# A change to a kernel

A Trainium2 kernel in raw Bass. Each change is traced through the code before it is run; then its result is given, and at the end why.

## The inputs

From the reference program:

~~~python
D_MODEL = 1024
BATCH = 1
SEQ = 256
DEPTH = 2
GRID_W = 64
CTX_LEN = 256
HEAD_DIM = 64
ATT_Q_HEADS = 8
ATT_KV_HEADS = 2
ATT_WINDOW = 128
ATT_BLOCK = 128
RET_HEADS = 4
RET_CHUNK = 128
RET_K_SCALE = HEAD_DIM ** -0.5
CONV_CH = 256
CONV_WIDTH = 31
ROPE_BASE = 10000.0
ROPE_FREQS = HEAD_DIM // 4
D_ATT = ATT_Q_HEADS * HEAD_DIM
D_RET = RET_HEADS * HEAD_DIM
D_MIX = D_ATT + D_RET + CONV_CH
ATT_KV_W = ATT_KV_HEADS * HEAD_DIM
C_ATT_K = 0
C_ATT_V = C_ATT_K + ATT_KV_W
C_RET_K = C_ATT_V + ATT_KV_W
C_RET_V = C_RET_K + D_RET
KV_COLS = C_RET_V + D_RET
C_ATT_Q = KV_COLS
C_RET_Q = C_ATT_Q + D_ATT
C_RET_G = C_RET_Q + D_RET
C_CONV = C_RET_G + D_RET
IN_COLS = C_CONV + 2 * CONV_CH
D_FF = 2816
N_EXPERTS = 8
TOP_K = 2
D_FF_EXPERT = 3584
N_DENSE = (DEPTH + 1) // 2
N_MOE = DEPTH // 2
EPS = 1e-6
NEG_INF = -1e30
kernel_name = 'hybrid_parallel_heads_dit_block'
~~~

The reference program's inputs, by name, type and shape:

~~~text
x: float32 [1, 256, 1024]
c: float32 [1, 1024]
ctx: float32 [1, 256, 1024]
c_ctx: float32 [1024]
ada_w: float32 [2, 1024, 6144]
ada_b: float32 [2, 6144]
norm1_w: float32 [2, 1024]
norm2_w: float32 [2, 1024]
w_in: float32 [2, 1024, 2304]
w_out: float32 [2, 1024, 1024]
q_norm_w: float32 [2, 64]
k_norm_w: float32 [2, 64]
attn_sink: float32 [2, 8]
ret_decay_f: float32 [2, 4]
ret_decay_b: float32 [2, 4]
ret_gn_w: float32 [2, 256]
conv_w: float32 [2, 31, 256]
conv_b: float32 [2, 256]
conv_ln_w: float32 [2, 256]
conv_ln_b: float32 [2, 256]
ffn_w_gate: float32 [1, 1024, 2816]
ffn_w_up: float32 [1, 1024, 2816]
ffn_w_down: float32 [1, 2816, 1024]
router_w: float32 [1, 1024, 8]
moe_w_gate: float32 [1, 8, 1024, 3584]
moe_w_up: float32 [1, 8, 1024, 3584]
moe_w_down: float32 [1, 8, 3584, 1024]
~~~

## The kernel

This version passes the check below. Parts that the changes do not touch are left out, as marked.

~~~python
from contextlib import ExitStack
import concourse.bass as bass
from concourse import mybir
ALU = mybir.AluOpType
ACT = mybir.ActivationFunctionType
AX = mybir.AxisListType
F32 = mybir.dt.float32
F32R = mybir.dt.float32r
I32 = mybir.dt.int32
P = 128
D_MODEL, SEQ, CTX_LEN, DEPTH = 1024, 256, 256, 2
HEAD_DIM, Q_HEADS, KV_HEADS, RET_HEADS = 64, 8, 2, 4
CONV_CH, CONV_WIDTH = 256, 31
D_FF, N_EXPERTS, D_FF_EXPERT = 2816, 8, 3584
GRID_W, ROPE_BASE, WINDOW = 64, 10000.0, 128
EPS = 1e-6
KT = D_MODEL // P
# ... lines 18 to 21 left out
SLICE = 512
ITEM = KT * SLICE // 2
RAW = 4
# ... lines 25 to 27 left out
FF_TILES = D_FF // P
EF_SLICES = D_FF_EXPERT // SLICE
PAIRS = N_EXPERTS // 2
SLICES = N_EXPERTS * EF_SLICES
ITEMS = 6 * SLICES
TURN_IN = 10
HALF_FF = FF_TILES // 2
ADA_SLICES = 6 * D_MODEL // SLICE
EARLY = 4
ADA_COLS = 2 * ADA_SLICES
COND_PAD = 30
# ... lines 39 to 46 stand in the diff
PRODUCT_TAPS = ((0, 0, 0, 0, 1, 2, 3, 4, 4, 4, 4, 4, 4, 1), (6, 6, 6, 6, 6, 1))
READOUT = (1, 1)
CONV_TURN = (14, 6)
CREDIT = 2
# ... lines 51 to 100 left out
def build(nc, io, place):
    ctx = ExitStack()
    with ctx:
        def sb(name, shape, dt=F32):
            return ctx.enter_context(nc.sbuf_tensor(name, shape, dt))
        def sem(name):
            return ctx.enter_context(nc.semaphore(name))
# ... lines 108 to 113 left out
        _, YS_t = phase(("gap_ys", TT * D_MODEL, F32), ("YS", 2 * D_MODEL, F32R))
# ... lines 115 to 117 left out
        ada = sb("ada", [P, 48, 2])
        scl = sb("scl", [P, 2, KT, 2])
        cload = sb("cload", [P, 2, KT])
        cond = sb("cond", [P, KT, 2 * COND_PAD + 2])
        biasr = sb("biasr", [2 * ADA_SLICES, SLICE])
# ... lines 123 to 155 left out
        top = sb("top", [P, 7, TT, N_EXPERTS])
        best = sb("best", [P, 8, TT])
        most = sb("most", [P, 2])
# ... lines 159 to 165 stand in the diff
        ident = table("identity")
        cos64 = table("cos").rearrange("p (t k) -> p t k", t=TT)
        sin64 = table("sin").rearrange("p (t a h f) -> p t a h f", t=TT, a=2, h=2)
        expo = table("exponents").rearrange("p (w d) -> p w d", d=2)
        KB = 256
        raw_t, parts_t = phase(("raw", 32 * KB, F32), ("parts", 64 * KB, F32R))
        row_t = [None] * 3
        for group, row_kb in ((0, 92), (1, 27), (2, 27)):
            _, row_t[group] = phase((f"gap_row{group}", row_kb * KB, F32), (f"row{group}", SLICE, F32))
        _, RT_t = phase(("gap_RT", 76 * KB, F32), ("RT", 8 * KB, F32))
        _, more0_t, _, more1_t = phase(("gap_more0", 104 * KB, F32), ("more0", 8 * KB, F32), ("gap_more1", 8 * KB, F32), ("more1", 8 * KB, F32))
        _, PT_t = phase(("gap_PT", 64 * KB, F32), ("PT", 8 * KB, F32))
        _, CA0_t = phase(("gap_CA0", 92 * KB, F32), ("CA0", 2 * KB, F32))
        _, distance_t = phase(("gap_distance", 80 * KB, F32), ("distance", 4 * KB, F32))
        CBW = SEQ + CONV_WIDTH - 1
        (_, AD_t, CB_t, AKT, _, decay_t, SC_t, gb, _, VW_t, hTr_t, proj_t, QK_t, RO_t, ST_t, mask_t) = phase(
# ... lines 182 to 185 left out
        _, heads_t, _, hTf_t, _, xn_t = phase(
# ... lines 187 to 190 left out
        _, SG_t, YG_t, _, HFr_t, HF_t = phase(
            ("gap_sg", 88 * KB, F32), ("SG", 4 * KB, F32), ("YG", 4 * KB, F32), ("gap_hfr", 32 * KB, F32),
            ("HFr", 44 * KB, F32R), ("HF", 4 * KB, F32))
        _, XEr_t, HTr_t, SA_t, ACC_t, xnr_t, HE_t, XF_t, SGE_t, GBX, PA0_t = phase(
# ... lines 195 to 197 left out
        _, xnx_t = phase(("gap_xnx", 24 * KB, F32), ("xnx", 8 * KB, F32))
        _, hx0_t, _, hx1_t = phase(("gap_hx0", 88 * KB, F32), ("hx0", 4 * KB, F32), ("gap_hx1", 80 * KB, F32), ("hx1", 4 * KB, F32))
        _, hxc_t = phase(("gap_hxc", 72 * KB, F32), ("hxc", 8 * KB, F32))
# ... lines 201 to 218 left out
        PT = PT_t[:, :].rearrange("p (b k) -> p b k", b=4)
        def ada_slot(r):
            t = raw[:, r, :] if r < RAW else (more0_t, more1_t)[r - RAW][:, :]
            return t.rearrange("p (k n) -> p k n", k=KT // 2)
# ... lines 223 to 226 left out
        QK = QK_t[:, :].rearrange("p (t h d) -> p t h d", t=NT, d=HEAD_DIM)
# ... lines 228 to 231 left out
        TMP = AD_t[:, 0:1280]
        AQT = heads_t[:, 0:2048].rearrange("p (r t n) -> p r t n", r=4, t=NT)
        RT = RT_t[:, :].rearrange("p (b t n) -> p b t n", b=4, t=NT)
# ... lines 235 to 244 left out
        YG = YG_t[:, :].rearrange("p (b n) -> p b n", b=2)
        HF = HF_t[:, :].rearrange("p (b n) -> p b n", b=2)
        HFr = HFr_t[:, :].rearrange("p (two f n) -> p two f n", two=2, f=HALF_FF)
        HFr_f = HFr_t[:, :].bitcast(F32).rearrange("p (two f n) -> p two f n", two=2, f=HALF_FF)
# ... lines 249 to 259 left out
        YS = YS_t[:, :].rearrange("p (two n) -> p two n", two=2)
        YS_f = YS_t[:, :].bitcast(F32).rearrange("p (two n) -> p two n", two=2)
        raw_loaded = [sem(f"raw_loaded{i}") for i in range(RAW + 2)]
        expert_loaded = [sem(f"expert_weights_loaded{i}") for i in range(WEIGHTS // LOAD)]
        hi_ready, lo_ready = sem("weights_high_ready"), sem("weights_low_ready")
# ... lines 265 to 270 stand in the diff
        mix_hi, mix_lo = sem("mix_high_ready"), sem("mix_low_ready")
        conv_full, conv_gone = sem("conv_bank_full"), sem("conv_bank_evacuated")
        product = sem("conv_product_ready")
# ... lines 274 to 281 left out
        small_in, bias_in, router_in = sem("small_in"), sem("bias_in"), sem("router_in")
# ... lines 283 to 316 left out
        v_step, a_step, p_step = sem("vector_step"), sem("scalar_step"), sem("gpsimd_step")
# ... lines 318 to 320 left out
            def after(s, n=1):
                seen[s] = seen.get(s, 0) + n
                eng.wait_ge(s, seen[s])
# ... lines 324 to 326 left out
            def step(ins):
                n[0] += 1
                ins.then_inc(s, 1)
                eng.wait_ge(s, n[0])
# ... lines 331 to 350 left out
        ff_split = [(0, 4), (4, 8), (8, HALF_FF)]
        order_in = []
        adas = []
        ADA_FIRST = [0, 2 * EARLY, 2 * EARLY + 2 * ADA_SLICES, 4 * ADA_SLICES]
# ... lines 355 to 357 left out
        def ada_item(layer, s, half, r):
            w = io["ada_w"][layer][:, s * SLICE:(s + 1) * SLICE].rearrange("(p k) n -> p k n", k=KT)
            k0, k1 = HALVES[half]
            order_in.append((True, len(adas)))
# ... lines 362 to 374 stand in the diff
            first["in", layer] = len(items)
            n = 0
            for a, b in IN_SLICES:
# ... lines 378 to 384 stand in the diff
                    split_item([cols(io["w_out"][layer], h * SLICE, (h + 1) * SLICE, k0, k1)],
                               k1 - k0, SLICE, n % 2, (n + layer) % 2)
                    n += 1
            if layer == 0:
                first["ffn"] = len(items)
                n = 0
                for p0 in range(0, FF_TILES, HALF_FF):
# ... lines 392 to 402 stand in the diff
        loads_before = [0] * (RAW + 2)
        split_loaded, ada_loaded = {}, {}
        for is_ada, n in order_in:
            r, more = (adas[n][3], 1) if is_ada else (items[n][3], len(items[n][0]))
            loads_before[r] += more
            (ada_loaded if is_ada else split_loaded)[n] = loads_before[r]
# ... lines 409 to 433 left out
        def _(pe):
# ... lines 435 to 468 left out
            def next_item():
                n = n_i[0]
                n_i[0] += 1
                _, k, width, _, s = items[n]
                pe.wait_ge(lo_ready, n + 1)
# ... lines 474 to 483 left out
            def keep_busy(out, n):
                for _ in range(n):
                    nc.tensor.matmul(out, ident, ident, start=True, stop=True)
            n_h = [0]
# ... lines 488 to 494 stand in the diff
                w = ada_slot(r)
                b = rows_bank[group]
                c0 = COND_PAD - 2 * s
                for j in range(KT // 2):
                    mm = nc.tensor.matmul(b[32 * j:32 * j + 32, :], cond[:, half * KT // 2 + j, c0:c0 + 32], w[:, j, :],
# ... lines 500 to 506 stand in the diff
                    out = OB[:, ADA_COLS * j + c0:ADA_COLS * j + c1]
# ... lines 508 to 513 stand in the diff
                    .then_inc(vectors_full, 1)
            def turn_normalized(streams, first_chunk=0, last_chunk=KT):
                if first_chunk == 0:
                    after(xn_ready, TT * len(streams))
# ... lines 518 to 562 left out
            def conv_slice(layer):
# ... lines 564 to 566 left out
                for ct in range(2):
                    for half in (1, 0):
                        if done:
                            pe.wait_ge(conv_gone, CONV_OUTS * layer + done)
# ... lines 571 to 573 left out
                        c0 = half * CONV_CH + ct * P
                        for k in range(KT):
# ... lines 576 to 582 left out
                            if k == KT - 1:
                                mm.then_inc(conv_full, 1)
# ... lines 585 to 673 left out
            def attention(layer):
# ... lines 675 to 677 left out
                pe.wait_ge(conv_gone, CONV_OUTS * (layer + 1))
# ... lines 679 to 703 left out
                last = len(its) // 2
                for m in range(last + 2):
# ... lines 706 to 722 left out
                    if m < last:
                        for _ in range(ADA_ITEMS[layer][m]):
# ... lines 725 to 743 left out
            def spread_gate(group, streams):
                for s in streams:
                    for half in range(2):
                        b = open_a()
                        for i in range(4):
                            c = group * KT + half * 4 + i
                            mm = nc.tensor.matmul(b[:, i * P:(i + 1) * P], ada[:, c, s:s + 1].broadcast_to([P, P]), ident,
                                                  start=True, stop=True)
# ... lines 752 to 758 stand in the diff
                    for k0, k1 in HALVES:
                        n, hi, lo = next_item()
                        for i, t in enumerate(tiles):
# ... lines 762 to 773 left out
                            if half == 0 and k0 == 0:
                                if i == 0:
                                    after(att_read)
# ... lines 777 to 783 stand in the diff
                                job[("gates", layer)] = d_a[0] - 1
                    last_use[n] = (v_full, n_v[0])
                    if layer:
# ... lines 787 to 848 left out
            def down_order(f0, f1, tiles):
                if f1 == HALF_FF:
                    return [(f, t) for t in tiles for f in range(f0, f1)]
                return [(f, t) for f in range(f0, f1) for t in tiles]
            def dense_ffn():
                first_hidden()
                for p0 in range(0, FF_TILES, HALF_FF):
                    for f in range(max(p0, 1), p0 + HALF_FF):
                        n, hi, lo = next_item()
                        for half in range(2):
                            b = open_a(("gate", f)) if half == 0 else open_v(("up", f))
                            c0 = half * P
                            for k in range(KT):
                                mm = three(b[:, :], (hi[:, k, c0:c0 + P], lo[:, k, c0:c0 + P]),
# ... lines 863 to 868 stand in the diff
                    if p0:
                        turn_vectors()
                    for half in range(2 if p0 == 0 else 1):
                        outs = [open_v() for _ in range(NT)]
                        for f0, f1 in ff_split:
# ... lines 874 to 879 stand in the diff
                                tok = slice(t * P, (t + 1) * P)
                                mm = three(outs[t][:, :], (HFr[:, 0, f, tok], HFr[:, 1, f, tok]),
                                           (hi[:, f - f0, :], lo[:, f - f0, :]), f == 0, f == HALF_FF - 1)
                                if f == HALF_FF - 1:
                                    mm.then_inc(v_full, 1)
                            if f1 < HALF_FF:
# ... lines 886 to 889 left out
                for s in range(2):
                    outs = [open_v() for _ in range(TT)]
                    for j, (f0, f1) in enumerate(ff_split):
# ... lines 893 to 895 left out
                        if s and f1 == HALF_FF:
                            turn_stream(0)
                        for f, t in down_order(f0, f1, range(TT)):
                            tok = slice((s * TT + t) * P, (s * TT + t + 1) * P)
                            mm = three(outs[t][:, :], (HFr[:, 0, f, tok], HFr[:, 1, f, tok]),
                                       (hi[:, f - f0, :], lo[:, f - f0, :]), f == 0, f == HALF_FF - 1)
                            if f == HALF_FF - 1:
                                mm.then_inc(v_full, 1)
                        if s and f1 < HALF_FF:
                            part_used(n, mm)
                    last_use[n] = (v_full, n_v[0])
            def routing():
# ... lines 908 to 927 left out
                nc.tensor.matmul(b[:, 0:8], table("before"), chosen[:, 0, :], start=True, stop=True)
                nc.tensor.matmul(b[:, 8:16], table("ones"), chosen[:, 0, :], start=True, stop=False)
                nc.tensor.matmul(b[:, 8:16], table("before"), chosen[:, 1, :], start=False, stop=True)
                nc.tensor.matmul(b[:, 16:24], table("ones"), chosen[:, 0, :], start=True, stop=False)
                nc.tensor.matmul(b[:, 16:24], table("ones"), chosen[:, 1, :], start=False, stop=True).then_inc(v_full, 1)
            def experts(part):
                G, U, Y, T, M = bank[0], bank[1], bank[2:4], bank[4:6], bank[6:8]
                s0 = part * SLICES
# ... lines 936 to 967 left out
                def weights(m):
                    pe.wait_ge(lo_ready, BASE + part * ITEMS + m + 1)
                    return [w.rearrange("p (k n) -> p k n", n=SLICE) for w in (high[:, m % PARTS, :], low[:, m % WEIGHTS, :])]
                def gate_or_up(g, n, b, half_used, full):
                    e = g // EF_SLICES
                    if g:
                        pe.wait_ge(gate_read if b is G else up_read, s0 + g)
# ... lines 975 to 983 left out
                def turn(g):
                    pe.wait_ge(up_read, s0 + g + 1)
                    if g >= 2:
                        pe.wait_ge(ht_ready, s0 + g - 1)
# ... lines 988 to 990 left out
                def down(g, n, halves=(0, 1), closing=False):
                    pe.wait_ge(ht_ready, s0 + g + 1)
# ... lines 993 to 1079 left out
        def _(sp):
            sp.dma_start(cload[:, 0, :], io["c"].rearrange("b (p k) -> (b p) k", k=KT)).then_inc(c_in, 16)
            sp.dma_start(cload[:, 1, :], io["c_ctx"].rearrange("(p k) -> p k", k=KT)).then_inc(c_in, 16)
            sp.dma_start(const[:, :], io["shape_tables"][:, 0:nconst]).then_inc(tables_in, 16)
            sp.dma_start(X[:, 0:TT, :], io["x"].rearrange("b (t p) n -> p (b t) n", p=P)).then_inc(x_in, 16)
            sp.dma_start(X[:, TT:NT, :], io["ctx"].rearrange("b (t p) n -> p (b t) n", p=P)).then_inc(x_in, 16)
            holder = [None] * (RAW + 2)
# ... lines 1087 to 1096 stand in the diff
                    continue
                srcs, k, width, _, _ = items[n]
                if n == first["ffn"] + 2:
                    sp.wait_ge(act_mix, 1)
                dst = raw[:, s, 0:k * width].rearrange("p (k n) -> p k n", k=k)
                part_w = width // len(srcs)
                for j, src in enumerate(srcs):
                    sp.dma_start(dst[:, :, j * part_w:(j + 1) * part_w], src).then_inc(raw_loaded[s], 16)
            def expert_loads(part):
                sp.wait_ge(lo_ready, BASE + part * ITEMS)
                sp.wait_ge(act_mix, DEPTH)
                sp.wait_ge(cols_full, DEPTH + 1)
                for m in range(0, ITEMS, LOAD):
# ... lines 1110 to 1112 left out
                    if count > 0:
                        sp.wait_ge(free, count)
                    if kind == "down":
                        r0 = s * SLICE + half * 2 * P
                        rows = io["moe_w_down"][0][e, r0:r0 + LOAD * 2 * P, :]
                    else:
                        r0 = half * 4 * P
                        rows = io["moe_w_" + kind][0][e, r0:r0 + LOAD * 4 * P, s * SLICE:(s + 1) * SLICE]
                    at = m % WEIGHTS
                    dst = loaded[:, at:at + LOAD, :].rearrange("p s n -> p (s n)").rearrange("p (k n) -> p k n", n=rows.shape[1])
                    sp.dma_start(dst, rows.rearrange("(k p) n -> p k n", p=P)).then_inc(expert_loaded[at // LOAD], 16)
            def store(part):
                n = part * 2 * TT
                for h in range(2):
                    c = slice(h * 512, (h + 1) * 512)
                    for t in range(TT):
                        n += 1
                        sp.wait_ge(out_ready, n)
                        sp.dma_start(io["out"][0, t * P:(t + 1) * P, c], X[:, t, c]).then_inc(out_in, 16)
            expert_loads(0)
            store(0)
            sp.wait_ge(most_ready, 1)
            over = sp.value_load(mosti[0:1, 0:1], min_val=0, max_val=SEQ)
            with sp.If(over > P):
                expert_loads(1)
                store(1)
                sp.wait_ge(out_in, 2 * 16 * 2 * TT)
            sp.wait_ge(out_in, 16 * 2 * TT)
        @block.scalar
        def _(act):
# ... lines 1143 to 1152 left out
            def split_to(stop):
                while n_hi[0] < stop:
                    n = n_hi[0]
                    n_hi[0] += 1
                    _, k, width, r, s = items[n]
                    act.wait_ge(raw_loaded[r], 16 * split_loaded[n])
# ... lines 1159 to 1162 left out
            def small_loads(layer):
                if layer == 0:
                    act.dma_start(biasr[:, :], io["ada_b"].rearrange("l (s n) -> (l s) n", n=SLICE)).then_inc(bias_in, 16)
# ... lines 1166 to 1184 left out
            def modulate_start():
                for i, (kp, s) in enumerate(FIRST_ORDER):
                    for kq in {0: range(3), 4: range(3, KT // 2)}.get(i, ()):
                        b = take()
                        for kk in range(2):
                            k = 2 * kq + kk
                            ins = nc.scalar.activation(hTf[:, k, SEQ:2 * SEQ], b[:, kk * SEQ:(kk + 1) * SEQ], ACT.Identity,
                                                       bias=ada[:, k, 1:2], scale=scl[:, 0, k, 1:2])
# ... lines 1193 to 1196 left out
            def modulate_first():
                for kp in range(KT // 2):
                    b = take()
                    for kk in range(2):
                        k = 2 * kp + kk
                        ins = nc.scalar.activation(hx[k // 4][:, k % 4, :], b[:, kk * SEQ:(kk + 1) * SEQ], ACT.Identity,
                                                   bias=ada[:, k, 0:1], scale=scl[:, 0, k, 0:1])
# ... lines 1204 to 1214 left out
            def modulate_second(s):
                c = slice(s * SEQ, (s + 1) * SEQ)
                for kp in range(1, KT // 2, 2):
                    b = take()
                    for kk in range(2):
                        k = 2 * kp + kk
                        ins = nc.scalar.activation(hTf[:, k, c], b[:, kk * SEQ:(kk + 1) * SEQ], ACT.Identity,
                                                   bias=ada[:, 3 * KT + k, s:s + 1], scale=scl[:, 1, k, s:s + 1])
# ... lines 1223 to 1234 left out
            def attention(layer, base):
# ... lines 1236 to 1246 left out
                act.wait_ge(conv_gone, CONV_OUTS * (layer + 1))
                act.wait_ge(att_read, 1 + layer * (NT + 1))
                last = len(its) // 2
# ... lines 1250 to 1281 left out
            def experts(part):
                G, U, Y, T, M = bank[0], bank[1], bank[2:4], bank[4:6], bank[6:8]
                s0, e0 = part * SLICES, part * N_EXPERTS
                def gathered_left(p):
                    n = part * PAIRS + p
                    act.wait_ge(gather_full, 2 * n + 1)
                    for k in range(4):
                        ins = nc.scalar.activation(XF[:, k, :, :].rearrange("p e s -> p (e s)"),
                                                   (M if p else (G, U))[k // 2][:, (k % 2) * 2 * P:(k % 2 + 1) * 2 * P], ACT.Identity,
                                                   bias=ada[:, 3 * KT + k, 0:1], scale=scl[:, 1, k, 0:1])
# ... lines 1292 to 1300 left out
                def expert_high(e, closing=False):
                    for h in range(2):
                        if closing and h == 0:
                            act.wait_ge(y_left, part + 1)
                        else:
                            act.wait_ge(down_done, s0 + EF_SLICES * (e + 1) + CREDIT)
                        nc.scalar.activation(YS[:, 0, h * 512:(h + 1) * 512], Y[h][:, :], ACT.Copy).then_inc(y_high, 1)
                def turned(g):
                    act.wait_ge(h_turned, s0 + g + 1)
                    if g >= 2:
                        act.wait_ge(down_done, s0 + g - 1 + CREDIT)
                    nc.scalar.activation(HTr[:, g % 2, 0, :], T[g % 2][:, :], ACT.Copy).then_inc(ht_hi, 1)
                def slices():
                    for g in range(SLICES):
                        n = items_in(g)
                        split_expert(n[0], part)
                        act.wait_ge(gate_full, s0 + g + 1)
                        if g >= 2:
                            act.wait_ge(up_read, s0 + g - 1)
# ... lines 1320 to 1345 left out
            for layer in range(DEPTH):
# ... lines 1347 to 1360 left out
                def decay_logs():
                    after(dneg_ready)
                    step(nc.scalar.activation(dln[:, :, :], dneg[:, :, :], ACT.Exp))
                    nc.scalar.activation(dln[:, :, :], dln[:, :, :], ACT.Ln, bias=1.0).then_inc(dln_ready, 1)
# ... lines 1365 to 1394 left out
                def conv_gate(ct):
                    act.wait_ge(conv_full, CONV_OUTS * layer + 2 * ct + 1)
                    nc.scalar.activation(SC[:, ct, 0:ncol], VB[3][:, 0:ncol], ACT.Sigmoid).then_inc(conv_gone, 1)
# ... lines 1398 to 1425 left out
                if layer:
                    for t in range(TT):
                        squares((t,))
                        b = take()
                        for k in range(4, KT):
                            ins = nc.scalar.activation(hTs[:, k, t * P:(t + 1) * P], b[:, (k - 4) * P:(k - 3) * P], ACT.Identity,
                                                       bias=ada[:, 3 * KT + k, 0:1], scale=scl[:, 1, k, 0:1])
# ... lines 1433 to 1436 left out
                if layer == 0:
# ... lines 1438 to 1443 left out
                    def hidden_high(f):
                        act.wait_ge(v_done, job[("up", f)] + 1)
                        nc.scalar.activation(HFr[:, 0, f % HALF_FF, :], HF[:, f % 2, :], ACT.Copy).then_inc(ff_hi, 1)
# ... lines 1447 to 1478 left out
        def _(pool):
# ... lines 1480 to 1489 left out
            for layer in range(DEPTH):
# ... lines 1491 to 1493 left out
                pool.wait_ge(lo_ready, first["in", layer])
# ... lines 1495 to 1512 left out
                for k in range(1, CONV_WIDTH):
# ... lines 1514 to 1518 left out
                    nc.gpsimd.tensor_tensor(acc, acc, CP[:, k % PRODUCTS, 0:ns, :], ALU.add).then_inc(pool_tap, 1)
# ... lines 1520 to 1535 left out
        def _(dve):
# ... lines 1537 to 1541 left out
            def split_to(stop):
                while n_lo[0] < stop:
                    n = n_lo[0]
                    n_lo[0] += 1
                    _, k, width, r, s = items[n]
                    dve.wait_ge(hi_ready, n + 1)
                    nc.vector.tensor_tensor(parts[:, s, 1, 0:k * width], raw[:, r, 0:k * width], parts_f[:, s, 0, 0:k * width],
                                            ALU.subtract).then_inc(lo_ready, 1)
# ... lines 1550 to 1554 left out
            def emptied():
                dve.wait_ge(v_done, n_v[0])
            def tt(out, a, b, op):
                return nc.vector.tensor_tensor(out, a, b, op)
            def copy_out(out, src):
                nc.vector.tensor_copy(out, src).then_inc(v_done, 1)
            def per_group(v, width):
                return v.unsqueeze(2).broadcast_to([P, v.shape[1], width])
            def ada_rows(group):
# ... lines 1564 to 1573 stand in the diff
            def scale_columns(which, ready, n):
                c = (1 + 3 * which) * KT
                nc.vector.scalar_tensor_tensor(scl[:, which, :, :], ada[:, c:c + KT, :], 1.0,
                                               vcols[:, which * KT:(which + 1) * KT].unsqueeze(2).broadcast_to([P, KT, 2]),
                                               ALU.add, ALU.mult).then_inc(ready, 1)
# ... lines 1579 to 1591 left out
            def modulate_latent(which, kp):
                b = take()
                for kk in range(2):
                    k = 2 * kp + kk
                    ins = nc.vector.tensor_scalar(hTf[:, k, 0:SEQ], b[:, kk * SEQ:(kk + 1) * SEQ], scl[:, which, k, 0:1],
                                                  ada[:, 3 * which * KT + k, 0:1], ALU.mult, ALU.add)
# ... lines 1598 to 1656 left out
            def head_squares(layer, t):
# ... lines 1658 to 1667 left out
                nc.vector.tensor_reduce(qss[:, t, lo:], sq[:, 64 * lo:640].rearrange("p (h d) -> p h d", d=HEAD_DIM),
                                        AX.X, ALU.add).then_inc(qss_ready, 1)
            def head_norm(layer, t):
# ... lines 1671 to 1679 left out
                last = tt(QK[:, t, 8:10, :], QK[:, t, 8:10, :], qkw[:, 1, :].unsqueeze(1).broadcast_to([P, 2, HEAD_DIM]), ALU.mult)
                if t < TT:
# ... lines 1682 to 1690 left out
                    last = tt(QK[:, t, :, :], a_, TMP[:, 640:1280].rearrange("p (h d) -> p h d", d=HEAD_DIM), ALU.add)
                last.then_inc(qk_ready, 1)
# ... lines 1693 to 1730 left out
            def retention(layer, base):
                tiles = tiles_of(layer)
                next_tap = [0]
                def early_taps(count):
                    if next_tap[0] == 0:
                        emptied()
                        dve.wait_ge(conv_gone, CONV_OUTS * layer + 2)
# ... lines 1738 to 1740 left out
                def conv_value(ct):
                    ns = 2 if layer == 0 else 1
                    dve.wait_ge(conv_full, CONV_OUTS * layer + 2 * ct + 2)
# ... lines 1744 to 1770 left out
                nc.vector.tensor_copy(AKT, OB[:, :]).then_inc(att_read, 1)
# ... lines 1772 to 1782 left out
            def readout(layer):
# ... lines 1784 to 1796 left out
                nc.vector.tensor_reduce(lnv[:, 0:g], w, AX.X, ALU.add).then_inc(ro_var, 1)
# ... lines 1798 to 1807 left out
            def attention(layer, base):
# ... lines 1809 to 1811 left out
                dve.wait_ge(conv_gone, CONV_OUTS * (layer + 1))
                last = len(its) // 2
                for m in range(last + 2):
                    if m < last:
                        r, turn = its[2 * m][1], (m // 4) % 2
                        k0 = 0 if its[2 * m][0] < TT else SEQ
                        for n in (2 * m, 2 * m + 1):
                            t, _, g = its[n]
# ... lines 1820 to 1823 left out
                            nc.vector.tensor_tensor_reduce(SC[:, n % 4, k0:], b[:, k0:], mask[:, t % TT, k0:], 1.0, 3 * BIG_NEG,
                                                           ALU.add, ALU.max, mx[:, turn, head:head + 1]).then_inc(v_done, 1)
                        emptied()
                        nc.vector.scalar_tensor_tensor(negm[:, turn, r:r + 5:4], mx[:, turn, r:r + 5:4], -(HEAD_DIM ** -0.5),
                                                       nsink[:, r:r + 5:4], ALU.mult, ALU.min).then_inc(negm_ready, 1)
                        if m % 4 == 3:
                            dve.wait_ge(negm_ready, layer_negm + m + 1)
                            tt(esink[:, turn, :], negm[:, turn, :], sink[:, :], ALU.add).then_inc(sarg_ready, 1)
                        for c in taps_in(layer, m):
                            tap(layer, c)
                    if m % 4 == 3 and 7 <= m < last:
                        mix_low(layer, order_of(layer)[m // 4 - 1], 0)
                    if m >= READOUT[layer]:
                        for _ in range(2 if layer else 1):
                            next(rest, None)
                    if m >= CONV_TURN[layer]:
# ... lines 1840 to 1847 stand in the diff
                        after(esink_ready)
                        step(tt(rsum[:, turn, :], rsum[:, turn, :], esink[:, turn, :], ALU.add))
                        step(nc.vector.reciprocal(rsum[:, turn, :], rsum[:, turn, :]))
                        dve.wait_ge(att_done, base + 2 * m - 2)
                        tt(proj[:, tile, C_Q:C_RQ].rearrange("p (h d) -> p h d", d=HEAD_DIM), OB[:, :].rearrange("p (h d) -> p h d", d=HEAD_DIM),
# ... lines 1853 to 1860 left out
            def conv_norm(layer):
# ... lines 1862 to 1865 left out
                emptied()
# ... lines 1867 to 1879 left out
                tt(c, c, lnb[:, :].unsqueeze(1).broadcast_to([P, nt, 256]), ALU.add).then_inc(ln_ready, 1)
# ... lines 1881 to 1890 left out
            def route():
# ... lines 1892 to 1907 left out
                tt(chosen, first, second, ALU.add).then_inc(mask_ready, 1)
# ... lines 1909 to 1923 left out
            def place_tokens(part):
                rank, chosen = top[:, 6, :, :], top[:, 0, :, :]
                if part:
                    nc.vector.tensor_scalar(rank, rank, -float(P), None, ALU.add).then_inc(rank_moved, 1)
# ... lines 1928 to 1939 left out
            def split_expert(m, part):
                dve.wait_ge(hi_ready, BASE + part * ITEMS + m + 1)
                tt(low[:, m % WEIGHTS, :], loaded[:, m % WEIGHTS, :], high_f[:, m % PARTS, :], ALU.subtract).then_inc(lo_ready, 1)
            def experts(part):
                U, Y, T, M = bank[1], bank[2:4], bank[4:6], bank[6:8]
                comb = top[:, 5, :, :]
                s0, e0 = part * SLICES, part * N_EXPERTS
# ... lines 1947 to 1971 left out
                def turned(g):
                    dve.wait_ge(ht_hi, s0 + g + 1)
                    tt(HTr[:, g % 2, 1, :], T[g % 2][:, :], HTr_f[:, g % 2, 0, :], ALU.subtract).then_inc(ht_ready, 1)
                def slices():
                    for g in range(SLICES):
# ... lines 1977 to 1991 left out
                        dve.wait_ge(up_full, s0 + g + 1)
                        dve.wait_ge(gate_read, s0 + g + 1)
                        if g >= 2:
                            dve.wait_ge(h_turned, s0 + g - 1)
# ... lines 1996 to 2008 left out
                def last_out(e):
# ... lines 2010 to 2014 left out
                    for h in range(2):
                        c = slice(h * 512, (h + 1) * 512)
                        for t in range(TT):
# ... lines 2018 to 2023 left out
                            tt(X[:, t, c], X[:, t, c], ACC[:, t, c], ALU.add).then_inc(out_ready, 1)
# ... lines 2025 to 2042 left out
            nc.vector.memset(cond[:, :, :], 0.0).then_inc(cond_clear, 1)
            dve.wait_ge(tables_in, 16)
            att_base = 0
            for layer in range(DEPTH):
# ... lines 2047 to 2051 left out
                if layer == 0:
                    ada_rows(0)
                    vectors()
                    ada_columns(0)
# ... lines 2056 to 2058 left out
                projections(layer)
                retention(layer, att_base + NT)
                attention(layer, att_base + NT)
                att_base += NT + 8 * len(tiles)
# ... lines 2063 to 2069 stand in the diff
                dve.wait_ge(a_done, job[("gates", layer)] + 1)
                for t in order_of(layer):
                    add_gated(0, t, False)
                split_to(O + 4 if layer else O + 5)
# ... lines 2074 to 2083 left out
                else:
                    for t in range(TT):
# ... lines 2086 to 2088 left out
                        for k in range(4):
                            ins = nc.vector.tensor_scalar(hTs[:, k, t * P:(t + 1) * P], b[:, k * P:(k + 1) * P], scl[:, 1, k, 0:1],
                                                          ada[:, 3 * KT + k, 0:1], ALU.mult, ALU.add)
                        ins.then_inc(v_done, 1)
                if layer == 0:
                    n = first["ffn"] + 3
                    def hidden_low(f):
                        after(ff_hi)
                        tt(HFr[:, 1, f % HALF_FF, :], HF[:, f % 2, :], HFr_f[:, 0, f % HALF_FF, :], ALU.subtract).then_inc(ff_lo, 1)
                    for p0 in range(0, FF_TILES, HALF_FF):
                        for f in range(p0, p0 + HALF_FF):
# ... lines 2100 to 2102 left out
                                dve.wait_ge(ff_lo, f - 1)
                            tt(HF[:, f % 2, :], b[:, :], SG[:, f % 2, :], ALU.mult).then_inc(v_done, 1)
                            if f > p0:
# ... lines 2106 to 2118 stand in the diff
                                split_to(min(n, first["in", 1]))
                    for t in range(TT):
                        add_gated(1, t, True)
# ... lines 2122 to 2154 left out
~~~

## The check

Each version is built for the chip and then run in the instruction-level simulator with its race detector on. The run must end, and the outputs must be finite and agree with the reference within bounds. A version can fail by a data race, a semaphore race, a deadlock, NaN or inf, wrong values, a read of memory that it has not written, or a refusal by the build. The simulator fills memory that was never written with NaN and refuses most reads of bytes that still belong to an earlier tile.

## Change 1, to the kernel above

~~~diff
--- before.py
+++ after.py
@@ -39,8 +39,12 @@
 RO_TAP = (1, 13)
 CONV_OUTS = 4
 PRODUCTS = 4
-ADA_ITEMS = ((2, 1, 2, 1, 2, 1, 2, 1, 2, 2, 2, 2, 2, 2, 0, 0), (2, 3, 2, 3, 2, 2, 2, 0))
+ADA_ITEMS = ((2, 1, 2, 1, 2, 1, 2, 1, 2, 2, 2, 2, 2, 2, 0, 0), (0,) * 8)
 ADA_SLOTS = (0, 1, RAW, RAW + 1)
+LATE_SLOT = RAW - 1
+LATE = 2 * (ADA_SLICES - EARLY)
+LATE_STEP = [1 + i if i < 10 else HALF_FF + i - 10 for i in range(LATE)]
+LATE_COLUMNS = {3: 0, 5: 1, 7: 2, 9: 3, HALF_FF + 2: 5, HALF_FF + 4: 6, HALF_FF + 6: 7}
 EARLY_TAPS = ({(0, 3): 9, (1, 1): 2, (1, 3): 6}, {(0, 1): 6, (0, 3): 10})
 LAST_EARLY = (2, 3)
 TAPS = ((2, 2, 2, 1, 1, 1, 1, 1, 1), (3, 3, 3, 3))
@@ -159,7 +163,7 @@
         mosti = sb("mosti", [P, 1], I32)
         bank = [ctx.enter_context(nc.psum_tensor(f"bank{i}", [P, 512], F32)) for i in range(8)]
         VB, AB, OB = bank[0:4], bank[4:7], bank[7]
-        rows_bank = (OB, VB[3], VB[3])
+        rows_bank = (OB, VB[3])
         def table(name):
             a, n = place[name]
             return const[:, a:a + n]
@@ -265,6 +269,7 @@
         slot_used = sem("parts_used")
         cond_clear = sem("cond_cleared")
         ada_used = sem("modulation_weights_used")
+        late_used, late_columns = sem("late_modulation_weights_added"), sem("late_modulation_columns_made")
         distance_in = sem("distances_in")
         rows_out, cols_full, vectors_full = sem("modulation_rows_ready"), sem("modulation_columns_full"), sem("vectors_full")
         h_hi, h_lo = sem("h_high_ready"), sem("h_low_ready")
@@ -362,13 +367,14 @@
             adas.append((w[:, k0:k1, :], s, half, r))
         def ada_items(group):
             slices = ([(0, s) for s in range(EARLY)],
-                      [(0, s) for s in range(EARLY, ADA_SLICES)] + [(1, s) for s in range(EARLY)],
-                      [(1, s) for s in range(EARLY, ADA_SLICES)])[group]
+                      [(0, s) for s in range(EARLY, ADA_SLICES)] + [(1, s) for s in range(EARLY)])[group]
             n = 0
             for layer, s in slices:
                 for half in range(2):
                     ada_item(layer, s, half, ADA_SLOTS[n % 4] if group else n % RAW)
                     n += 1
+        def late_item(i):
+            ada_item(1, EARLY + i // 2, i % 2, LATE_SLOT)
         for layer in range(DEPTH):
             if layer == 0:
                 ada_items(0)
@@ -378,7 +384,8 @@
                 for k0, k1 in HALVES:
                     split_item([cols(io["w_in"][layer], a, b, k0, k1)], k1 - k0, b - a, n % 2, (n + layer) % 2)
                     n += 1
-            ada_items(layer + 1)
+            if layer == 0:
+                ada_items(1)
             first["out", layer] = len(items)
             for h in range(2):
                 for k0, k1 in HALVES:
@@ -392,11 +399,15 @@
                     for f in range(p0, p0 + HALF_FF):
                         split_item([cols(io["ffn_w_gate"][0], f * P, (f + 1) * P), cols(io["ffn_w_up"][0], f * P, (f + 1) * P)],
                                    KT, 2 * P, n % 3, n % 3)
+                        if f % HALF_FF >= 3 and f - 3 in LATE_STEP:
+                            late_item(LATE_STEP.index(f - 3))
                         n += 1
                     for h in range(2):
                         for f0, f1 in ff_split:
                             split_item([io["ffn_w_down"][0][(p0 + f0) * P:(p0 + f1) * P, h * SLICE:(h + 1) * SLICE]
                                         .rearrange("(k p) n -> p k n", p=P)], f1 - f0, SLICE, n % 3, n % 3)
+                            if p0 == 0 and h == 0:
+                                late_item(LATE_STEP.index(HALF_FF - 3 + ff_split.index((f0, f1))))
                             n += 1
                 assert n % 3 == 1
         BASE = len(items)
@@ -488,7 +499,7 @@
             def ada_product():
                 n = n_h[0]
                 n_h[0] += 1
-                group = 0 if n < ADA_FIRST[1] else 1 if n < ADA_FIRST[2] else 2
+                group = 0 if n < ADA_FIRST[1] else 1
                 opening, closing = n == ADA_FIRST[group], n + 1 == ADA_FIRST[group + 1]
                 _, s, half, r = adas[n]
                 pe.wait_ge(raw_loaded[r], 16 * ada_loaded[n])
@@ -500,7 +511,7 @@
                                           start=opening, stop=closing)
                 mm.then_inc(ada_used, 1)
             def fold_rows(group):
-                c0, c1 = ((0, 2 * EARLY), (0, ADA_COLS), (2 * EARLY, ADA_COLS))[group]
+                c0, c1 = ((0, 2 * EARLY), (0, ADA_COLS))[group]
                 fold = table("fold")[:, c0:c1]
                 bias = table("bias_mixed" if group == 1 else "bias_same")[0:2 * ADA_SLICES, c0:c1]
                 for j in range(SLICE // P):
@@ -508,6 +519,18 @@
                     nc.tensor.matmul(out, row[group][:, j * P:(j + 1) * P], fold, start=True, stop=False)
                     mm = nc.tensor.matmul(out, biasr[:, j * P:(j + 1) * P], bias, start=False, stop=True)
                 mm.then_inc(cols_full, 1)
+            def late_sums(i):
+                pe.wait_ge(late_used, 2 * (i + 1))
+                if i == 0:
+                    for j in range(SLICE // P):
+                        out = OB[:, P + ADA_COLS * j + 2 * EARLY:P + ADA_COLS * (j + 1)]
+                        nc.tensor.matmul(out, biasr[:, j * P:(j + 1) * P],
+                                         table("bias_same")[0:2 * ADA_SLICES, 2 * EARLY:ADA_COLS], start=True, stop=True)
+                for j in range(SLICE // P):
+                    c = ADA_COLS * j + 2 * (EARLY + i)
+                    mm = nc.tensor.matmul(OB[:, c:c + 1], YG[:, i % 2, j * P:(j + 1) * P], table("ones")[:, 0:1],
+                                          start=True, stop=True)
+                mm.then_inc(cols_full if 2 * i + 2 == LATE else late_columns, 1)
             def turn_vectors():
                 after(small_in, 16 * N_COLUMNS)
                 nc.tensor.transpose(OB[:, 96:96 + 2 * KT + 2], vrows[:, :], ident[0:2 * KT + 2, 0:2 * KT + 2])\
@@ -752,7 +775,8 @@
                         mm.then_inc(a_full, 1)
             def project_out(layer):
                 tiles = order_of(layer)
-                after(rows_out)
+                if layer == 0:
+                    after(rows_out)
                 ring_v[0] = len(VB)
                 for half in range(2):
                     outs = {}
@@ -777,7 +801,8 @@
                                     turn_attended(layer, tiles[-1])
                                 if i == len(tiles) // 2 - 1:
                                     turn_rest(layer)
-                                    fold_rows(layer + 1)
+                                    if layer == 0:
+                                        fold_rows(1)
                             if half == 0 and k0 and i == 0:
                                 after(mod2_ready)
                                 spread_gate(2, (0, 1) if layer == 0 else (0,))
@@ -863,6 +888,8 @@
                                            (hTr[:, 0, k, :], hTr[:, 1, k, :]), k == 0, k == KT - 1)
                             mm.then_inc(a_full if half == 0 else v_full, 1)
                         last_use[n] = (v_full, n_v[0])
+                        if f in LATE_COLUMNS:
+                            late_sums(LATE_COLUMNS[f])
                     if p0 == 0:
                         spread_gate(5, (0, 1))
                         gate_rows_out = d_a[0]
@@ -874,6 +901,8 @@
                             n, hi, lo = next_item()
                             if half == 0:
                                 after(ff_lo, f1 - f0)
+                            if p0 == 0 and half == 0 and f0 == ff_split[1][0]:
+                                late_sums(4)
                             if p0 == 0 and half == 0 and f1 == HALF_FF:
                                 pe.wait_ge(a_done, gate_rows_out)
                             for f, t in down_order(f0, f1, range(NT)):
@@ -1087,10 +1116,15 @@
             for is_ada, n in order_in:
                 s = adas[n][3] if is_ada else items[n][3]
                 if is_ada and s == RAW:
-                    sp.wait_ge(conv_full, CONV_OUTS * (1 if n < ADA_FIRST[2] else 2))
+                    sp.wait_ge(conv_full, CONV_OUTS)
+                if is_ada and n == ADA_FIRST[2]:
+                    sp.wait_ge(cols_full, 2)
                 if holder[s] is not None:
                     was_ada, before = holder[s]
-                    sp.wait_ge(ada_used if was_ada else lo_ready, before + 1)
+                    if was_ada and before >= ADA_FIRST[2]:
+                        sp.wait_ge(late_used, before - ADA_FIRST[2] + 1)
+                    else:
+                        sp.wait_ge(ada_used if was_ada else lo_ready, before + 1)
                 holder[s] = (is_ada, n)
                 if is_ada:
                     sp.dma_start(ada_slot(s), adas[n][0]).then_inc(raw_loaded[s], 16)
@@ -1564,10 +1598,40 @@
                 dve.wait_ge(ada_used, ADA_FIRST[group + 1])
                 nc.vector.tensor_copy(row[group], rows_bank[group][:, :]).then_inc(rows_out, 1)
             def ada_columns(group):
-                s0, s1 = ((0, EARLY), (0, ADA_SLICES), (EARLY, ADA_SLICES))[group]
+                s0, s1 = ((0, EARLY), (0, ADA_SLICES))[group]
                 after(cols_full)
                 step(nc.vector.tensor_copy(ada[:, :, :].rearrange("p (s j) r -> p j s r", s=ADA_SLICES)[:, :, s0:s1, :],
                                            OB[:, 0:96].rearrange("p (j s r) -> p j s r", s=ADA_SLICES, r=2)[:, :, s0:s1, :]))
+            def add_late(step_of):
+                if step_of not in LATE_STEP:
+                    return
+                i = LATE_STEP.index(step_of)
+                n = ADA_FIRST[2] + i
+                _, s, half, r = adas[n]
+                out, w = YG[:, (i // 2) % 2, :], ada_slot(r)
+                dve.wait_ge(raw_loaded[r], 16 * ada_loaded[n])
+                if half:
+                    dve.wait_ge(late_used, i)
+                else:
+                    emptied()
+                    if i >= 4:
+                        dve.wait_ge(late_columns, i // 2 - 1)
+                for j in range(KT // 2):
+                    k = half * KT // 2 + j
+                    c = cond[:, k, COND_PAD:COND_PAD + 1]
+                    if k == 0:
+                        ins = nc.vector.tensor_scalar(out, w[:, j, :], c, None, ALU.mult)
+                    else:
+                        ins = nc.vector.scalar_tensor_tensor(out, w[:, j, :], c, out, ALU.mult, ALU.add)
+                    if j < KT // 2 - 1:
+                        step(ins)
+                ins.then_inc(late_used, 1)
+            def late_ada_columns():
+                after(cols_full)
+                out = ada[:, :, :].rearrange("p (s j) r -> p j s r", s=ADA_SLICES)[:, :, EARLY:, :]
+                bias, sums = (OB[:, a:a + 96].rearrange("p (j s r) -> p j s r", s=ADA_SLICES, r=2)[:, :, EARLY:, :] for a in (P, 0))
+                step(nc.vector.tensor_copy(out, bias))
+                step(tt(out[:, :, :, 0], out[:, :, :, 0], sums[:, :, :, 0], ALU.add))
             def vectors():
                 after(vectors_full)
                 step(nc.vector.tensor_copy(vcols[:, :], OB[:, 96:96 + 2 * KT + 2]))
@@ -1840,8 +1904,8 @@
                         next(norm, None)
                     if m == last - 1:
                         split_to(first["out", layer] + 2)
-                    if m == last:
-                        ada_rows(layer + 1)
+                    if m == last and layer == 0:
+                        ada_rows(1)
                     if m % 4 == 1 and m >= 5:
                         turn = (m // 4 - 1) % 2
                         tile = order_of(layer)[m // 4 - 1]
@@ -2063,7 +2127,8 @@
                 mix_low(layer, order_of(layer)[-1], 0)
                 for t in order_of(layer):
                     mix_low(layer, t, 1)
-                ada_columns(layer + 1)
+                if layer == 0:
+                    ada_columns(1)
                 scale_columns(1, mod2_ready, layer + 1)
                 O = first["out", layer]
                 split_to(O + 3)
@@ -2106,13 +2171,17 @@
                                 hidden_low(f - 1)
                             n += 1
                             split_to(n)
+                            add_late(f)
                         hidden_low(p0 + HALF_FF - 1)
                         if p0:
                             vectors()
+                            late_ada_columns()
                             scale_columns(0, mod1_ready, 2)
                         for half in range(2 if p0 == 0 else 1):
                             for j in range(len(ff_split)):
                                 if j == len(ff_split) - 1:
+                                    if p0 == 0 and half == 0:
+                                        dve.wait_ge(late_columns, 5)
                                     for t in tiles:
                                         add_gated(half, t, False)
                                 n += 1
~~~

### Trace

1. The diff, in its order.
 - Constants: `ADA_ITEMS[1]` becomes eight zeros; `LATE_SLOT`=3, `LATE`=16, `LATE_STEP`, `LATE_COLUMNS` are new.
 - `rows_bank` loses group 2; semaphores `late_used` and `late_columns` are new.
 - Item list: group 2 becomes sixteen `late_item`s on raw slot 3, interleaved with the FFN items.
 - PE: `ada_product` and `fold_rows` lose group 2; `late_sums` is new (OB, YG, biasr); `project_out` waits on `rows_out` only in layer 0.
 - SP: new waits on `cols_full` and `late_used`.
 - DVE: `add_late`, `late_ada_columns`, a wait on `late_columns` 5; `ada_rows`/`ada_columns` only for groups 0 and 1.

2. Constants. ADA_SLICES = 6·1024/512 = 12, EARLY = 4, HALF_FF = 11. LATE = 16; `LATE_STEP` is 1..10 then 11..16. `ADA_FIRST` = [0, 8, 32, 48]. The layer 0 entries of `ADA_ITEMS` sum to 12+12 = 24 = 32−8. In layer 1, `last` is 2 tiles × 8 heads / 2 = 8, the length of the zero tuple. The counts agree.

3. Do late items arrive in index order, where DVE needs them? Gate/up items f=4..10 give indices 0..6. The first-half downs with h==0 give 8, 9, 10, that is indices 7, 8, 9. Items f=14..19 give 10..15. On DVE `n` starts at ffn+3, so step f splits FFN item f+3. Step 1 splits f=4, then `add_late(1)` takes late 0, which SP issues right after f=4. Step 8 splits the first down item and takes late 7. Six down steps bring `n` to the split of f=13; step 11 splits f=14 and takes late 10. Step 16 takes late 15. The orders match.

4. Slot 3 reuse. Its last holder is ada 7, so late 0 waits `ada_used` 8 and `cols_full` 2. Late i waits `late_used` ≥ i, the previous DVE accumulation's completion. One load is in flight, so `raw_loaded[3]` has no overlapping increments. FFN items use slots n%3, hence 0..2.

5. Does slot 3 overlap live data? Raw is 32 KB, so slot 3 is 24..32 KB; `row1` begins at 27 KB and is read by `fold_rows(1)`. `sp.wait_ge(cols_full, 2)` is that product's increment. `xnx` also lies at 24..32 KB; its uses are left out. Slot 3 is finished at step 16, and no printed line uses `xnx` between `cols_full` 2 and that point.

6. Deadlock between PE and DVE? `late_sums(0)` at f=3 waits `late_used` 2, from DVE step 2, which needs only PE's up(2). Late 4 at step 5 waits `late_columns` 1, produced at PE f=3. Late 8 at step 9 waits 3, from f=7. `late_sums(4)` at the second down piece needs 10, from step 10, which needs only up(10). Late 10 at step 11 waits 4; late 12 at step 13 waits 5; late 14 at step 15 waits 6, from `late_sums(5)` at f=13, which needs 12 from step 12. `late_sums(7)` at f=17 needs 16, from step 16. Every edge points backward.

7. YG overwrites. Pair p writes buffer p%2. Pair 2 waits sum 0 and pair 5 (late 10) waits sums 0..3, covering the earlier PE reader. `add_gated`'s use of YG is not printed; before it in half 0 stands `dve.wait_ge(late_columns, 5)`, which covers sums 0..4. At the end `late_ada_columns` waits `cols_full` 3, which covers sums 5..7. Each even late also begins with `emptied()`, waiting on a later `v_done` of the strict-FIFO VectorE, behind older DVE uses. Within a late item each of the first three operations is stepped; the odd half waits `late_used` i. The same-engine read-after-write that the Trainium skill's VectorE page warns about is therefore waited for.

8. Arithmetic. The cond window `c0 = COND_PAD - 2*s` puts column 30 at row 2s, stream 0, which is the scalar column of `add_late`. The four k values of each half use `half*KT//2 + j`, so two halves sum k 0..7 per partition. The matmul with one column of ones sums the 128 partitions into `24*j + 2*(4+i)`, matching `(j s r)`. The bias goes to 128+24j+8..128+24(j+1), in `bias_same` columns 8..24, formerly group 2's. Context columns receive bias only; layer 1 spreads gates for stream 0 alone and its printed second modulation reads stream 0. The values remain finite.

9. OB bank. Does `start=True` clear an open accumulation? The Trainium skill's PSUM page says that it clears written bits for the bank, not the data; each late group is one closed matmul. Bias ends at column 224, and `turn_vectors` uses 96..114, separate from the sums and bias. `late_sums(0)` follows `late_used` 2, after DVE's stepped `ada_columns(1)` read. DVE reads OB next after `vectors_full` and `cols_full`, when PE's writes are complete. No printed FFN matmul then writes OB.

10. Operands. YG, raw, cond and `ones` are F32. `scalar_tensor_tensor` has two SBUF tensors starting on partition 0. The final `tt` has one PSUM input, within the one-PSUM-input rule. Bias for r=0,1 and sums for r=0 are written in all eight slices before being read.

11. ada overwritten while still read? `late_ada_columns` changes groups 2..5 in layer 0's second FFN half. `spread_gate(5)` on PE precedes `late_sums(7)`, and matmuls complete in order. Second-modulation reads feed `hTr`, already consumed by those FFN products. Closed.

12. Removed waits. `cols_full` 3 now arrives in layer 0, so `expert_loads` loses its meaning as a layer 1 bound. It formerly bounded the read of `row[2]`, which is gone. `lo_ready` BASE remains: DVE reaches `split_to(O + 4)` in layer 1 only after `add_gated(0, ...)`, whose operands come from PE's first half, after the old fold point. In layer 1 VB[3] was last the convolution bank; attention waits `conv_gone` 8. No later writer of `row[2]` exists.

13. No failure follows from the printed lines. The riskiest new access is YG, shared with `add_gated`; the `late_columns` waits, `emptied()` and `cols_full` 3 close it. The hidden uses of `xnx` and `add_gated` leave some residue. The forecast is a pass.

Verdict before the run: it passes the check (chance of passing: 80 in 100).

### Result

The version passed the check. It also gave the right result on a Trainium2 chip.

## Why change 1 passed

A near version failed with a data race:

~~~text
PsumBankConflict: PSUM bank conflict (core 0): DVE READ(bank7) and the earlier PE WRITE(bank7) both use PSUM bank 7, partitions 0-31, and nothing orders them: the earlier instruction is PE instruction #2693 and engine DVE is only synchronized with PE instructions through #2692.
Prior Instruction I-3145 :  PE Matmult wait:S[small_in]>=128 out=[dt.float32@bank7_set+96:[[512, 128], [1, 18]]] in=[dt.float32@const_set:[[856, 18], [1, 18]], dt.float32@vrows_set:[[128, 18], [1, 128]]] start_tensor_calc=True stop_tensor_calc=True is_transpose=True tile_size=(32, 128) tile_position=(0, 0)  update:S[vectors_full]++1
[cut]
~~~

From that version to this one:

~~~diff
--- before.py
+++ after.py
@@ -2175,6 +2175,6 @@
                         hidden_low(p0 + HALF_FF - 1)
                         if p0:
+                            vectors()
                             late_ada_columns()
-                            vectors()
                             scale_columns(0, mod1_ready, 2)
                         for half in range(2 if p0 == 0 else 1):
~~~

The fragile place is bank 7 (`OB`). PE writes the last late sums there at `f` = 17, incrementing `cols_full` to 3. After `f` = 21 it transposes the vectors into columns 96 to 113 with `turn_vectors()`, incrementing `vectors_full`.

On DVE `vectors()` stands before `late_ada_columns()`, so `after(vectors_full)` comes before any of these reads of the bank. The Trainium skill's TensorE page says matmuls complete in program order, and its Part 4 makes a transpose a matmul. The later transpose's increment therefore covers the earlier sums too.

The near version swapped the two calls. Its first reads waited for `cols_full` 3, which precedes the transpose. The message names that transpose, PE #2693 into bank7+96, unordered with a DVE read; the reader is likely the bias copy in `late_ada_columns`. DVE was synchronized through #2692, likely by the last `up` product. Disjoint columns did not help: the message faults the shared bank and partitions 0-31, and the PSUM page likewise counts collisions by bank and quadrant.

YG is protected separately by `emptied()`, the `late_columns` waits and, for the last sums, `cols_full` 3.

The trace in hindsight. The forecast was right. Step 9 came nearest to deciding it: it names `OB`, `turn_vectors` and the two waits. One sentence in it is false as an account of the waits: "DVE reads OB next after `vectors_full` and `cols_full`". The first read, the copy into `vcols`, has waited for `vectors_full` only; `after(cols_full)` comes afterwards, inside `late_ada_columns()`. The outcome stands because PE issues the transpose after `late_sums(7)`. The step also did not say that the order of the two DVE calls is what matters, and step 13 ranked YG as riskiest instead.

Steps 5 and 7 rested partly on left-out uses of `xnx` and `add_gated`. The passing check settles those doubts for the simulator, and the separate chip run gave the right result.

To carry over. When a change adds reads of a PSUM bank and quadrant that another engine writes in several steps, check that the first read waits for the last of those writes, even one to other columns of the bank, unless the writes it does not wait for themselves wait for the reads.
